# A change to a kernel

A Trainium2 kernel in raw Bass. Each change is traced through the code before it is run; then its result is given, and at the end why.

## The inputs

From the reference program:

~~~python
D_MODEL = 1024
BATCH = 1
SEQ = 256
DEPTH = 1
NSA_HEADS = 8
NSA_KV_GROUPS = 2
NSA_HPG = NSA_HEADS // NSA_KV_GROUPS
NSA_HEAD_DIM = 64
CMP_BLOCK = 32
CMP_STRIDE = 16
CMP_HIDDEN = 256
SLC_BLOCK = 64
SLC_TOPK = 16
WINDOW = 512
Q_BLOCK = 128
GDN_HEADS = 4
GDN_HEAD_DIM = 128
GDN_CONV = 4
GDN_CHUNK = 64
N_EXPERTS = 32
TOP_K = 4
D_EXPERT = 1024
SWIGLU_LIMIT = 7.0
SWIGLU_ALPHA = 1.702
MOE_ROW_BLOCK = 256
EPS = 1e-6
NEG = -1e30
NSA_WIDTH = NSA_HEADS * NSA_HEAD_DIM
NSA_KV_WIDTH = NSA_KV_GROUPS * NSA_HEAD_DIM
GDN_WIDTH = GDN_HEADS * GDN_HEAD_DIM
MIX_WIDTH = NSA_WIDTH + GDN_WIDTH
IN_SPLITS = (NSA_WIDTH, NSA_KV_WIDTH, NSA_KV_WIDTH, NSA_KV_WIDTH, NSA_KV_WIDTH, NSA_KV_WIDTH,
             NSA_KV_WIDTH, 3 * NSA_HEADS, 3 * GDN_WIDTH, GDN_WIDTH, GDN_HEADS, GDN_HEADS)
IN_WIDTH = sum(IN_SPLITS)
kernel_name = 'hybrid_nsa_gdn_moe_block'
~~~

The reference program's inputs, by name, type and shape:

~~~text
x: float32 [1, 256, 1024]
attn_norm_g: float32 [1, 1024]
w_in: float32 [1, 1024, 3360]
nsa_q_norm_g: float32 [1, 64]
nsa_kc_norm_g: float32 [1, 64]
nsa_ks_norm_g: float32 [1, 64]
nsa_kw_norm_g: float32 [1, 64]
cmp_k_pos: float32 [1, 32, 64]
cmp_k_w1: float32 [1, 2048, 256]
cmp_k_b1: float32 [1, 256]
cmp_k_w2: float32 [1, 256, 64]
cmp_k_b2: float32 [1, 64]
cmp_v_pos: float32 [1, 32, 64]
cmp_v_w1: float32 [1, 2048, 256]
cmp_v_b1: float32 [1, 256]
cmp_v_w2: float32 [1, 256, 64]
cmp_v_b2: float32 [1, 64]
nsa_out_norm_g: float32 [1, 512]
gdn_conv_w: float32 [1, 4, 1536]
gdn_a_log: float32 [1, 4]
gdn_dt_bias: float32 [1, 4]
gdn_out_norm_g: float32 [1, 128]
w_out: float32 [1, 1024, 1024]
ffn_norm_g: float32 [1, 1024]
router_w: float32 [1, 1024, 32]
router_b: float32 [1, 32]
exp_w_gate: float32 [1, 32, 1024, 1024]
exp_b_gate: float32 [1, 32, 1024]
exp_w_up: float32 [1, 32, 1024, 1024]
exp_b_up: float32 [1, 32, 1024]
exp_w_down: float32 [1, 32, 1024, 1024]
exp_b_down: float32 [1, 32, 1024]
~~~

## The kernel

This version passes the check below. Parts that the changes do not touch are left out, as marked.

~~~python
from contextlib import ExitStack
import concourse.bass as bass
from concourse import mybir
F32 = mybir.dt.float32
I32 = mybir.dt.int32
ACT = mybir.ActivationFunctionType
ALU = mybir.AluOpType
AX = mybir.AxisListType
P = 128
SEQ = 256
D = 1024
T2 = SEQ // P
KC = D // P
EPS = 1e-6
# ... lines 15 to 27 left out
HD = 128
# ... lines 29 to 32 left out
C_ONE = C_IO + CAP
# ... lines 34 to 50 left out
B_RB = B_GDN + HD
# ... lines 52 to 79 left out
def attn_steps():
    return [(t, b, g) for t in range(T2) for b in range(2) for g in range(2)]
PROJ = [("qkv", i) for i in QKV[1:]] + [("uz", t) for t in range(T2)]
def pe_front_order():
    j = [("hT", t, i) for t in range(T2) for i in range(2)]
    j += [("uc", t) for t in range(T2)] + [("vecT",)] + [("ub", t) for t in range(T2)]
    j += [("ua", 0), ("gc",), ("gb", 0), ("gb", 1), ("ua", 1)] + [("qkv", QKV[0]), ("qT", 0), ("kT", 0)]
    for i, (t, b, g) in enumerate(attn_steps()):
# ... lines 88 to 98 stand in the diff
        if i > 0:
            tt, bb, gg = attn_steps()[i - 1]
            j += [("pT", tt, bb, gg, s) for s in range(tt + 1)]
        if i < len(PROJ):
            j += [PROJ[i]]
    j += [("hid",), ("P", 1, 0), ("P", 1, 1), ("pT", 1, 1, 1, 0), ("pT", 1, 1, 1, 1)]
    fill = {1: [], 2: [("hidT",)], 3: [("cmp2",)], 4: [("kcT",)], 5: [], 6: [("pcT", 0)]}
    for lv in range(1, LEVELS):
# ... lines 107 to 128 left out
def hybrid_block(nc, a, out):
# ... lines 130 to 137 left out
    with ctx:
# ... lines 139 to 141 left out
        def sem(name):
            if name not in sems:
                sems[name] = ctx.enter_context(nc.semaphore(name))
            return sems[name]
# ... lines 146 to 157 left out
        vnew_ = tables[:, C_ONE + 3072:]
# ... lines 159 to 161 left out
        def at(name, lo, n):
            return ring[:, PLACE[REGIONS[name]] * 4096 + lo:PLACE[REGIONS[name]] * 4096 + lo + n]
# ... lines 164 to 174 left out
        vec = at("scan", 2048, P)
        gain = nsa[:, 3904:4928]
        gain2 = nsa[:, 0:1024]
        ident = marks[:, C_ID:C_ID + P]
        ones = cst[:, C_ONE:C_ONE + P]
        xt = x[:, :].rearrange("p (t d) -> p t d", t=T2)
        h = rA[:, :].rearrange("p (t d) -> p t d", t=T2)
# ... lines 182 to 187 stand in the diff
        kd = kgd[:, 512:1024].rearrange("p (h d) -> p h d", h=4)
        invT = [rC[:, 512 * t:512 * t + 512].rearrange("p (h s) -> p h s", h=4) for t in range(T2)]
        invU = [rC[:, 1024 + 512 * t:1536 + 512 * t].rearrange("p (h s) -> p h s", h=4) for t in range(T2)]
        invP = [rC[:, 2048 + 512 * t:2560 + 512 * t].rearrange("p (h s) -> p h s", h=4) for t in range(T2)]
        v4 = vn[:, :].rearrange("p (t h d) -> p t h d", t=T2, h=4)
        dec4 = dec[:, :].rearrange("p (t h c) -> p t h c", t=T2, h=4)
        qkm4 = dec4
        Lm = [qkn[:, :, 0:4, :], qkn[:, :, 4:8, :]]
# ... lines 196 to 199 left out
        vnew = vnew_[:, :].rearrange("p (t h e) -> p t h e", t=T2, h=4)
# ... lines 201 to 241 left out
        ssq = stat(16).rearrange("p (t n) -> p t n", t=T2)
        ssn = stat(24).rearrange("p (t n) -> p t n", t=T2)
        ssk = stat(1)
        sso = stat(8).rearrange("p (t n) -> p t n", t=T2)
# ... lines 246 to 293 left out
        def full(eng, job):
            eng.wait_ge(*signal_of(job))
            return ps[bank[job][0]]
        def read(ins, job):
            ins.then_inc(bank_read[bank[job][0]], 1)
        def copied(eng, job):
            b, n = bank[job]
            eng.wait_ge(bank_read[b], n + 1)
# ... lines 302 to 314 left out
        def bcast(ap, shape):
            return ap.to_broadcast(shape)
# ... lines 317 to 330 left out
        def _(sp):
            cols = {"q0": 1304, "q1": 1816, "q2": 2328, "b": 512, "a": 0, "z": 2840}
            def load(name):
# ... lines 334 to 340 left out
                elif name == "c":
                    sp.dma_start(v[:, :, 0:280], wi[:, :, 1024:1304]).then_inc(landed[s], 16)
                    sp.dma_start(v[:, :, 280:288], wi[:, :, 3352:3360]).then_inc(landed[s], 16)
                elif name in ("w1k", "w1v"):
# ... lines 345 to 347 left out
                elif name == "wo_gdn":
# ... lines 349 to 355 left out
            def row(lo, n, name, signal, part=(0, P), table=bc):
                sp.dma_start(table[part[0]:part[0] + part[1], lo:lo + n],
                             a[name][0].partition_broadcast(part[1])).then_inc(sem(signal), 16)
# ... lines 359 to 384 left out
            row(B_GDN, HD, "gdn_out_norm_g", "late_rows")
            row(B_RB, NE, "router_b", "late_rows")
            row(B_B1, 256, "cmp_k_b1", "late_rows", part=(0, 64), table=bcc)
            row(B_B1, 256, "cmp_v_b1", "late_rows", part=(64, 64), table=bcc)
# ... lines 389 to 401 left out
            def halves(r, turn, lo, hi):
                for j in range(lo, hi):
# ... lines 404 to 406 left out
            def chunks(r, turn, lo, hi):
                for j in range(lo, hi, 2):
# ... lines 409 to 443 left out
        def _(pe):
            order = iter(pe_front_order())
            def take(job):
                nxt = next(order)
                assert nxt == job, (nxt, job)
                b, n = bank[job]
                if n > 0:
                    pe.wait_ge(bank_read[b], n)
                return ps[b]
            def done(ins, job):
                ins.then_inc(signal_of(job)[0], 1)
            pe.wait_ge(sem("ident_landed"), 16)
            for t in range(T2):
                pe.wait_ge(sem("h_ready"), t + 1)
                for i in range(2):
                    o = take(("hT", t, i))
                    for c in range(4):
                        m = pe.transpose(o[:, c * P:(c + 1) * P], h[:, t, (4 * i + c) * P:(4 * i + c + 1) * P], ident)
                    done(m, ("hT", t, i))
            def natural(job, t, name, n):
# ... lines 464 to 466 left out
                copied(pe, ("hT", t, 0)), copied(pe, ("hT", t, 1))
                o = take((job, t))
# ... lines 469 to 471 left out
                done(m, (job, t))
            def qkv(i):
# ... lines 474 to 476 left out
                o = take(("qkv", i))
# ... lines 478 to 482 left out
                done(m, ("qkv", i))
            def turn4(job, cols):
                o = take(job)
                for hd in range(4):
                    m = pe.transpose(o[:, hd * P:(hd + 1) * P], cols(hd), ident)
                done(m, job)
            def heads(job, lhs, rhs):
                o = take(job)
                for hd in range(4):
                    n = len(lhs)
                    for i in range(n):
                        m = pe.matmul(o[:, hd * P:(hd + 1) * P], lhs[i][:, hd, :], rhs[i][:, hd, :],
                                      start=(i == 0), stop=(i == n - 1))
                done(m, job)
# ... lines 497 to 499 left out
            o = take(("vecT",))
            done(pe.transpose(o[:, 0:V_END], vec[0:V_END, :], ident[0:V_END, 0:V_END]), ("vecT",))
# ... lines 502 to 506 left out
            o = take(("gc",))
            for t in range(T2):
                m = pe.matmul(o[:, 4 * t:4 * t + 4], cst[:, C_TRI:C_TRI + P], gg[:, t, :], start=True, stop=True)
            done(m, ("gc",))
            for t in range(T2):
                o = take(("gb", t))
                for hd in range(4):
                    m = pe.matmul(o[:, hd * P:(hd + 1) * P], bcast(gg[:, t, hd:hd + 1], [P, P]),
                                  cst[:, C_TRI:C_TRI + P], start=True, stop=True)
                done(m, ("gb", t))
            natural("ua", 1, "a", 512)
            qkv(QKV[0])
            def turn_nsa(t):
                pe.wait_ge(sem("nrm_ready"), t + 1)
                turn4(("qT", t), lambda k: two_heads(nrm[:, t, 2 * k:2 * k + 2, :]))
                o = take(("kT", t))
                for b in range(2):
                    m = pe.transpose(o[:, b * P:(b + 1) * P], two_heads(nrm[:, t, 8 + 2 * b:10 + 2 * b, :]), ident)
                done(m, ("kT", t))
            def turn_nat(k):
# ... lines 527 to 539 stand in the diff
                t, b, g = steps[i]
                pe.wait_ge(sem("pr_ready"), i + 1)
                for s in range(t + 1):
                    turn4(("pT", t, b, g, s), lambda hh: pr[i % 2][:, hh, s * P:(s + 1) * P])
            def values(p):
                t, b, _ = steps[2 * p]
                for s in range(t + 1):
                    for g in range(2):
                        copied(pe, ("pT", t, b, g, s))
# ... lines 549 to 552 left out
            def cmp_hidden():
# ... lines 554 to 557 left out
                o = take(("hid",))
# ... lines 559 to 563 left out
                                          ringv(s).rearrange("p (j n) -> p j n", j=16)[:, 8 * hf + j, :],
                                          start=(j == 0), stop=(j == 7), skip_group_check=True)
                            if (v, hf, j) == (0, 1, 7):
                                m.then_inc(freed[sk], 1)
                done(m, ("hid",))
            turn_nsa(0)
            for i, (t, b, g) in enumerate(steps):
                if i == 3:
# ... lines 572 to 580 stand in the diff
                        for tt in range(T2):
                            m = pe.transpose(o[:, v * SEQ + tt * P:v * SEQ + (tt + 1) * P],
# ... lines 583 to 589 stand in the diff
                        pe.wait_ge(sem("U_ready"), tt + 1)
                        turn4(("T0", tt), lambda hd: invU[tt][:, hd, :])
                if (b, g) == (0, 0):
                    take(("OT", t))
                    copied(pe, ("qT", t)), copied(pe, ("kT", t))
                for k in range(2):
                    o = take(("s", t, b, g, k))
                    n = P * (t + 1)
                    m = pe.matmul(o[:, 0:2 * n], qT[:, 2 * g + k, t * P:(t + 1) * P], kbd[:, b, g, :, 0:n],
                                  start=True, stop=True)
                    done(m, ("s", t, b, g, k))
# ... lines 601 to 611 left out
            def level_input(lv, t):
                copied(pe, ("T0", t) if lv == 1 else ("TP", lv - 1, t))
# ... lines 614 to 618 left out
            def cmp_hidden_turned():
                pe.wait_ge(sem("hid_ready"), 1)
                o = take(("hidT",))
                for j in range(2):
                    m = pe.transpose(o[:, j * P:(j + 1) * P], hid[:, j * P:(j + 1) * P], ident)
                done(m, ("hidT",))
            def cmp_output():
                copied(pe, ("hidT",))
                pe.wait_ge(sem("w2_landed"), 32)
                o = take(("cmp2",))
# ... lines 629 to 632 left out
                done(m, ("cmp2",))
            def cmp_keys_turned():
                pe.wait_ge(sem("kcn_ready"), 1)
                o = take(("kcT",))
                done(pe.transpose(o[0:64, 0:64], kcn[0:64, :], ident[0:64, 0:64]), ("kcT",))
            def cmp_scores(t):
                copied(pe, ("kcT",))
                o = take(("sc", t))
# ... lines 641 to 643 left out
                done(m, ("sc", t))
            def cmp_weights(t):
                pe.wait_ge(sem("pc_ready"), t + 1)
                o = take(("pcT", t))
                for k in range(4):
                    m = pe.transpose(o[0:64, k * P:(k + 1) * P], two_heads(pc[:, k, :, :]), ident)
                done(m, ("pcT", t))
            def cmp_values(t):
                copied(pe, ("pcT", t))
                pe.wait_ge(sem("vc_ready"), 1)
                done(pe.matmul(ps[6 + t][:, :], vcb[0:64, :], pcT[0:64, :], start=False, stop=True,
                               skip_group_check=True), ("OT", t))
            for lv in range(1, LEVELS):
                if lv > 1:
                    for t in range(T2):
                        level_input(lv, t)
                        turn4(("UT", lv - 1, t), lambda hd: invT[t][:, hd, :])
                if lv == 2:
                    cmp_hidden_turned()
                elif lv == 3:
                    cmp_output()
                elif lv == 4:
                    cmp_keys_turned()
                elif lv == 6:
                    cmp_weights(0)
                for t in range(T2):
                    copied(pe, ("P", lv, t))
                    if lv > 1:
                        copied(pe, ("UT", lv - 1, t))
# ... lines 673 to 678 left out
                elif lv == 4:
                    cmp_scores(0)
                    cmp_scores(1)
            def token_norm(t):
                pe.wait_ge(sem("mixn_ready"), t + 1)
                copied(pe, ("OT", t))
                o = take(("ss", t))
                for k in range(4):
                    m = pe.matmul(o[:, 0:1], osq[:, t, k, :], ones[:, 0:1], start=(k == 0), stop=(k == 3))
                done(m, ("ss", t))
            def project(name, t, n):
                lo, sl = {"yg": (4, "wo_gdn"), "yn": (0, "wo_nsa")}[name]
# ... lines 691 to 693 left out
                if lo:
                    copied(pe, ("oT", t))
                else:
                    pe.wait_ge(sem("mixn_ready"), t + 1)
                o = take((name, t, n))
                for k in range(4):
                    m = pe.matmul(o[:, :], mixT[:, lo + k, t * P:(t + 1) * P], w[:, k, n * 512:(n + 1) * 512],
                                  start=(k == 0), stop=(k == 3))
                done(m, (name, t, n))
            def turn_gdn(t):
                pe.wait_ge(sem("og_ready"), t + 1)
                turn4(("oT", t), lambda hd: og[:, t, hd, :])
            def turn_x2(t, i):
                copied(pe, ("yg", t, i)), copied(pe, ("yn", t, i))
                turn4(("x2T", t, i), lambda c: xt[:, t, (4 * i + c) * P:(4 * i + c + 1) * P])
            def router(t):
                pe.wait_ge(sem("rw_ready"), 1)
                copied(pe, ("x2T", t, 0)), copied(pe, ("x2T", t, 1))
                o = take(("lg", t))
# ... lines 713 to 715 left out
                done(m, ("lg", t))
            copied(pe, ("PU", LEVELS - 1, 0))
            copied(pe, ("nat", 0, 2))
            heads(("uv",), [invU[0]], [v4[:, 0]])
            copied(pe, ("PU", LEVELS - 1, 1))
# ... lines 721 to 724 left out
            copied(pe, ("uv",))
# ... lines 726 to 729 left out
            copied(pe, ("s1",)), copied(pe, ("wT",)), copied(pe, ("nat", 1, 2))
            heads(("v1",), [invU[1], nwT], [v4[:, 1], S1])
# ... lines 732 to 736 left out
            copied(pe, ("v1",))
# ... lines 738 to 753 left out
            o = take(("pos",))
            pe.matmul(o[:, 0:NE], strict, chosen[:, 0, :], start=True, stop=True)
            pe.matmul(o[:, NE:3 * NE].rearrange("p (w n) -> p w n", w=2), ones,
                      bcast(chosen[:, 0:1, :], [P, 2, NE]), start=True, stop=False, skip_group_check=True)
            pe.wait_ge(sem("mask_ready"), T2)
            pe.matmul(o[:, NE:2 * NE], strict, chosen[:, 1, :], start=False, stop=True, skip_group_check=True)
            m = pe.matmul(o[:, 2 * NE:3 * NE], ones, chosen[:, 1, :], start=False, stop=True, skip_group_check=True)
            done(m, ("pos",))
# ... lines 762 to 791 left out
            def stream(o, r, turn, j0, lhs, opens=False, pieces=False):
                for j in (j0, j0 + 1):
# ... lines 794 to 797 left out
                    elif j < SINGLY or pieces and not apart:
# ... lines 799 to 869 left out
        def _(act):
            nchain = [0]
            def link(ins):
                nchain[0] += 1
                ins.then_inc(sem("act_chain"), 1)
                act.wait_ge(sem("act_chain"), nchain[0])
            def act_(o, i, f, **k):
                return nc.scalar.activation(o, i, f, **k)
            def copy(o, i):
                return nc.scalar.activation(o, i, ACT.Copy)
            def root(ap, wait, sqrt, n=1):
                act.wait_ge(sem(wait), n)
                act_(ap, ap, ACT.Sqrt).then_inc(sem(sqrt), 1)
            def evac(job, dst, src):
                for d_, s_ in zip(dst, src):
                    ins = copy(d_, s_)
                read(ins, job)
            def evac4(job, dst):
                o = full(act, job)
                evac(job, [dst], [o[:, :].rearrange("p (h d) -> p h d", h=4)])
            for t in range(T2):
                act.wait_ge(sem(f"x{t}_landed"), 16)
                act_(h[:, t, :], xt[:, t, :], ACT.Square, accum_out=ssx[:, t:t + 1]).then_inc(sem("ssx_ready"), 1)
                root(ssx[:, t:t + 1], "msx_ready", "rms_ready", t + 1)
            for t in range(T2):
                evac4(("hT", t, 0), hT[:, 0:4, t * P:(t + 1) * P])
# ... lines 896 to 903 left out
            link(act_(sc32, sc32, ACT.Exp))
            act_(eal, bc[:, B_AL:B_AL + 4], ACT.Exp).then_inc(sem("exp_ready"), 1)
            act.wait_ge(sem("sc1_ready"), 1)
            act_(gdt, sc32[:, :, 24:28], ACT.Ln).then_inc(sem("ln_ready"), 1)
# ... lines 908 to 912 left out
            act_(dec[:, :], dec[:, :], ACT.Exp)
            act_(qg, qg, ACT.Exp)
            act_(gcs[:, 1, :], gcs[:, 1, :], ACT.Exp)
            act_(glast, glast, ACT.Exp).then_inc(sem("decay_ready"), 1)
# ... lines 917 to 919 left out
            def silu(k):
                act.wait_ge(sem("conv_ready"), QKV.index(2 * k) + 2)
                for i in (2 * k, 2 * k + 1):
                    act_(cv[:, 2 * i:2 * i + 2, :], cv[:, 2 * i:2 * i + 2, :], ACT.Silu).then_inc(sem("silu_ready"), 1)
            def ev_nsa(t):
                o = full(act, ("qT", t))
                evac(("qT", t), [qT[:, :, t * P:(t + 1) * P]], [o[:, :].rearrange("p (k t) -> p k t", k=4)])
                act.wait_ge(sem("zeroed"), 1)
                o = full(act, ("kT", t))
                ov = o[:, 0:256].rearrange("p (b t) -> p b t", b=2)
                evac(("kT", t), [kbd[64 * p:64 * p + 64, :, g, p, t * P:(t + 1) * P] for g in range(2) for p in range(2)],
# ... lines 931 to 940 stand in the diff
                if i > 1:
                    act.wait_ge(sem("pT_used"), i // 2)
                for s in range(t + 1):
                    o = full(act, ("pT", t, b, g, s))
                    evac(("pT", t, b, g, s), [pT(t, g)[:, s, :]], [o[:, :]])
            for t in range(T2):
                o = full(act, ("ua", t))
                evac(("ua", t), [nrm[:, t, 0:8, :]], [o[:, :].rearrange("p (h d) -> p h d", h=8)])
                if t == 0:
                    root(ssn[:, 0, :], "ssn_ready", "sqn_ready")
            act.wait_ge(sem("cin_zeroed"), 1)
            ev_qkv(QKV[0])
            ev_nsa(0)
            root(ssn[:, 1, :], "ssn_ready", "sqn_ready", 2)
            for i, (t, b, g) in enumerate(steps):
                if i == 3:
# ... lines 957 to 964 stand in the diff
                    ov = o[:, :].rearrange("p (v t) -> p v t", v=2)
# ... lines 966 to 972 stand in the diff
                if i > 0:
                    ev_weights(i - 1)
                n = P * (t + 1)
                act.wait_ge(sem("max_ready"), i + 1)
                for hh in range(4):
                    ins = act_(pr[i % 2][:, hh, 0:n], pr[i % 2][:, hh, 0:n], ACT.Exp,
                               bias=mx[i % 2][:, hh:hh + 1], accum_out=den[i % 2][:, hh:hh + 1])
                ins.then_inc(sem("exp_done"), 1)
                if i == 2:
# ... lines 982 to 987 stand in the diff
                    name, j = PROJ[i]
                    if name == "qkv":
                        ev_qkv(j)
                    else:
                        o = full(act, ("uz", j))
# ... lines 993 to 1000 stand in the diff
            def ev_OT(t):
                o = full(act, ("OT", t))
                copy(oraw[:, t], o[:, :].rearrange("p (h n) -> p h n", h=4))
                read(act_(osq[:, t], o[:, :].rearrange("p (h n) -> p h n", h=4), ACT.Square), ("OT", t))
            for lv in range(1, LEVELS):
                if lv > 1:
                    for t in range(T2):
                        evac4(("P", lv, t), invP[t])
                        evac4(("UT", lv - 1, t), invU[t])
                if lv == 1:
                    copied(act, ("hid",))
                    act_(hid, hid, ACT.Gelu_apprx_tanh).then_inc(sem("hid_ready"), 1)
                elif lv == 2:
# ... lines 1014 to 1017 left out
                elif lv == 3:
                    root(ssk[0:64, :], "ssk_ready", "sqk_ready")
                elif lv == 4:
# ... lines 1021 to 1023 left out
                elif lv == 5:
                    for t in range(T2):
                        act.wait_ge(sem("smc_ready"), t + 1)
                        act_(smc[t], smc[t], ACT.Exp).then_inc(sem("ec_ready"), 1)
                elif lv == 6:
# ... lines 1029 to 1035 left out
            evac4(("s1",), S1)
            evac4(("o", 0), og[:, 0])
            ev_OT(0)
            ev_OT(1)
            root(sso[:, 0, :], "sso_ready", "sqo_ready", 1)
            root(rsn[:, 0:1], "rsn_ready", "rsn_sqrt", 1)
            root(rsn[:, 1:2], "rsn_ready", "rsn_sqrt", 2)
            evac4(("oT", 0), mixT[:, 4:8, 0:P])
            evac4(("o", 1), og[:, 1])
            root(sso[:, 1, :], "sso_ready", "sqo_ready", 2)
            evac4(("oT", 1), mixT[:, 4:8, P:2 * P])
            for t in range(T2):
                copied(act, ("yg", t, 1))
                act_(h2[:, t, :], xt[:, t, :], ACT.Square, accum_out=ssx2[:, t:t + 1]).then_inc(sem("ssx2_ready"), 1)
                for i in range(2):
                    evac4(("x2T", t, i), x2T[:, 4 * i:4 * i + 4, t * P:(t + 1) * P])
                root(ssx2[:, t:t + 1], "msx2_ready", "rms2_ready", t + 1)
# ... lines 1053 to 1056 left out
            act_(lg, lg, ACT.Exp).then_inc(sem("lge_ready"), 1)
# ... lines 1058 to 1065 left out
            def pair(r, turn, i, opens=False):
                it = r * PAIRS + turn * BODY + i
                for par in range(2):
# ... lines 1069 to 1071 left out
                    act_(m_sg, m_g, ACT.Sigmoid, scale=1.702).then_inc(sem("sg_ready"), 1)
# ... lines 1073 to 1102 left out
        def _(pool):
            nchain = [0]
            def link(ins):
                nchain[0] += 1
                ins.then_inc(sem("pool_chain"), 1)
                pool.wait_ge(sem("pool_chain"), nchain[0])
            G = nc.gpsimd
            told = {}
            def link_as(ins, name):
                told[name] = told.get(name, 0) + 1
                ins.then_inc(sem(name), 1)
                pool.wait_ge(sem(name), told[name])
            link_as(G.memset(cin[:, :, 0:3], 0.0), "cin_zeroed")
            for v in (vcb, kcb, pc):
                link(G.memset(v, 0.0))
            link_as(G.memset(kbd, 0.0), "zeroed")
            pool.wait_ge(sem("rw_landed"), 16)
            copied(pool, ("vecT",))
            rw8 = rw[:, :].rearrange("p (c n) -> p c n", c=KC)
            link_as(G.tensor_tensor(rw8, rw8, bcast(vT[:, V_FG:V_FG + 8].unsqueeze(2), [P, KC, NE]), ALU.mult), "rw_ready")
            pool.wait_ge(sem("decay_ready"), 1)
            pool.wait_ge(sem("kn_ready"), T2)
            link(G.tensor_tensor(kg, qkn[:, 1, 4:8, :], bcast(gcs[:, 1, :].unsqueeze(2), [P, 4, HD]), ALU.mult))
            link_as(G.tensor_tensor(kd, qkn[:, 0, 4:8, :], bcast(glast.unsqueeze(2), [P, 4, HD]), ALU.mult), "kgd_ready")
            pool.wait_ge(sem("const_landed"), 16)
            for lv in range(1, LEVELS):
                mask = bcast(cst[:, C_LV + (lv - 1) * P:C_LV + lv * P].unsqueeze(1), [P, 4, P])
# ... lines 1130 to 1138 stand in the diff
                    full(pool, ("uz", 1))
                    copied(pool, ("cmpT",))
                    for v in range(2):
                        link(G.memset(cx[:, v, :, :, NCMP:16], 0.0))
                    link(G.memset(hid, 0.0))
                    link(G.memset(hidT, 0.0))
                    for v in range(2):
                        for g in range(2):
                            pairs = cz[:, v, g, :].rearrange("p (c j i) -> p j c i", j=8, i=2)[:, :, :, 0]
                            for u in range(2):
                                rows = vT[:, V_POS + 16 * v + 8 * u:V_POS + 16 * v + 8 * u + 8].unsqueeze(2)
                                ins = G.tensor_tensor(cx[:, v, 8 * u:8 * u + 8, g, 0:NCMP],
                                                      pairs[:, :, u:u + NCMP], bcast(rows, [P, 8, NCMP]), ALU.add)
                                if (v, g, u) == (1, 1, 1):
                                    link_as(ins, "cx_ready")
# ... lines 1154 to 1160 stand in the diff
                    for t in range(T2):
                        copied(pool, ("uz", t))
                        link_as(G.tensor_tensor(z[:, t], z[:, t], bcast(bc[:, B_GDN:B_GDN + HD].unsqueeze(1), [P, 4, HD]),
                                                ALU.mult), "z_ready")
            for t in range(T2):
                copied(pool, ("OT", t))
                link_as(G.tensor_tensor(mixT[:, 0:4, t * P:(t + 1) * P], oraw[:, t],
                                        bcast(vT[:, V_OUTG:V_OUTG + 4].unsqueeze(2), [P, 4, P]), ALU.mult), "mixn_ready")
            pool.wait_ge(sem("gain2_landed"), 16)
            for t in range(T2):
                pool.wait_ge(sem("h2_scaled"), t + 1)
                link_as(G.tensor_tensor(place_of_runs(h2[:, t, :]), place_of_runs(h2[:, t, :]), rows_of_runs(gain2),
                                        ALU.mult), "h2_ready")
        @block.vector
        def _(dve):
            nchain = [0]
            V = nc.vector
            def link(ins):
                nchain[0] += 1
                ins.then_inc(sem("dve_chain"), 1)
                dve.wait_ge(sem("dve_chain"), nchain[0])
            told = {}
            def link_as(ins, name):
                told[name] = told.get(name, 0) + 1
                ins.then_inc(sem(name), 1)
                dve.wait_ge(sem(name), told[name])
            def link_read(ins, job):
                read(ins, job)
                copied(dve, job)
            def rstd(ap, n, wait, sqrt, name=None):
                link_as(V.tensor_scalar(ap, ap, 1.0 / n, EPS, ALU.mult, ALU.add), wait)
                dve.wait_ge(sem(sqrt), told[wait])
                if name:
                    link_as(V.reciprocal(ap, ap), name)
                else:
                    link(V.reciprocal(ap, ap))
            def h4(ap):
                return ap.rearrange("p (h s) -> p h s", h=4)
            for t in range(T2):
                dve.wait_ge(sem("ssx_ready"), t + 1)
                rstd(ssx[:, t:t + 1], D, "msx_ready", "rms_ready")
                dve.wait_ge(sem("gain_landed"), 16)
                link_as(V.scalar_tensor_tensor(out=h[:, t, :], in0=xt[:, t, :], scalar=ssx[:, t:t + 1], in1=gain,
# ... lines 1204 to 1207 left out
            def conv(i):
                copied(dve, ("qkv", i))
                for tap in range(4):
                    for u in range(2):
# ... lines 1212 to 1216 left out
                        else:
                            ins = V.scalar_tensor_tensor(out=cv[:, m, :], in0=src, scalar=w, in1=cv[:, m, :],
                                                         op0=ALU.mult, op1=ALU.add)
                    if tap < 3:
                        link(ins)
                    else:
                        link_as(ins, "conv_ready")
            dve.wait_ge(sem("const_landed"), 16)
            copied(dve, ("uc", 0)), copied(dve, ("uc", 1))
            dve.wait_ge(sem("decay_rows"), 32)
            link(V.tensor_tensor(gdt, uc[:, :, 152:156], bcast(bc[:, B_DT:B_DT + 4].unsqueeze(1), [P, T2, 4]), ALU.add))
# ... lines 1228 to 1230 left out
            link_as(V.tensor_scalar(gg, gdt, 0.0, None, ALU.max), "sc_ready")
            dve.wait_ge(sem("exp_ready"), 1)
            link_as(V.tensor_scalar(sc32, sc32, 1.0, None, ALU.add), "sc1_ready")
            dve.wait_ge(sem("ln_ready"), 1)
            link(V.tensor_tensor(gg, gg, gdt, ALU.add))
            link_as(V.scalar_tensor_tensor(out=gg, in0=gg, scalar=-1.0, in1=bcast(eal.unsqueeze(1), [P, T2, 4]),
                                        op0=ALU.mult, op1=ALU.mult), "g_ready")
            link(V.reciprocal(sc32, sc32))
            for t in range(T2):
                link(V.tensor_copy(bst4[:, t], bcast(sc32[:, t, 28:32].unsqueeze(2), [P, 4, P])))
                link(V.tensor_tensor(bst4[:, t], bst4[:, t],
                                     bcast(cst[:, C_STR:C_STR + P].unsqueeze(1), [P, 4, P]), ALU.mult))
            o = full(dve, ("gc",))
            link_read(V.tensor_copy(gcs, o[:, 0:8].rearrange("p (t n) -> p t n", t=T2)), ("gc",))
            for t in range(T2):
# ... lines 1246 to 1251 left out
                link_read(V.tensor_tensor(dec4[:, t], ov, bcast(cst[:, C_DM:C_DM + P].unsqueeze(1), [P, 4, P]), ALU.add), ("gb", t))
                link(V.tensor_tensor(dec4[:, t], dec4[:, t], bcast(gcs[:, t, :].unsqueeze(2), [P, 4, P]), ALU.subtract))
            link_as(V.tensor_tensor(glast, glast, gcs[:, 0, :], ALU.subtract), "gdiff_ready")
# ... lines 1255 to 1257 left out
            def nsa_norm(t):
                sq = vnew_[:, 0:768].rearrange("p (h d) -> p h d", h=12)
                copied(dve, ("ua", t))
                link(V.tensor_tensor(sq, nrm[:, t], nrm[:, t], ALU.mult))
                link(V.tensor_reduce(ssn[:, t, :], sq, AX.X, ALU.add))
                rstd(ssn[:, t, :], DH, "ssn_ready", "sqn_ready")
                link(V.tensor_tensor(nrm[:, t], nrm[:, t], bcast(ssn[:, t, :].unsqueeze(2), [P, 12, DH]), ALU.mult))
                dve.wait_ge(sem("gain_rows"), 48)
                for lo, n, row in ((0, 8, 0), (8, 2, 1), (10, 2, 2)):
                    gains = bc[:, B_G3 + row * DH:B_G3 + (row + 1) * DH].unsqueeze(1)
# ... lines 1268 to 1290 stand in the diff
            def step_scores(i):
                t, b, g = steps[i]
                n = P * (t + 1)
                p_ = pr[i % 2]
                if i > 1:
                    tt, bb, gg_ = steps[i - 2]
                    full(dve, ("pT", tt, bb, gg_, tt))
                mask = cst[:, C_CM + 2 * P - n:C_CM + 2 * P]
                for k in range(2):
                    o = full(dve, ("s", t, b, g, k))
                    link_read(V.scalar_tensor_tensor(out=p_[:, 2 * k:2 * k + 2, 0:n],
                                                     in0=o[:, 0:2 * n].rearrange("p (q s) -> p q s", q=2),
                                                     scalar=DH ** -0.5, in1=bcast(mask.unsqueeze(1), [P, 2, n]),
                                                     op0=ALU.mult, op1=ALU.add), ("s", t, b, g, k))
                link(V.tensor_reduce(mx[i % 2], p_[:, :, 0:n], AX.X, ALU.max))
                link_as(V.tensor_scalar(mx[i % 2], mx[i % 2], -1.0, None, ALU.mult), "max_ready")
            def step_weights(i):
# ... lines 1308 to 1311 left out
                link(V.reciprocal(d_, d_))
                link(V.tensor_tensor(d_, d_, gate(t, 1 + b)[:, 4 * g:4 * g + 4], ALU.mult))
                link_as(V.tensor_tensor(p_[:, :, 0:n], p_[:, :, 0:n], bcast(d_.unsqueeze(2), [P, 4, n]), ALU.mult), "pr_ready")
            nsa_norm(0)
            nsa_norm(1)
            for i in range(len(steps)):
                if i == 5:
                    for t in range(T2):
                        ov = h4(full(dve, ("kk", t))[:, :])
                        link_read(V.tensor_tensor(bst4[:, t], ov, bst4[:, t], ALU.mult), ("kk", t))
                elif i == 7:
                    for t in range(T2):
                        ov = h4(full(dve, ("qk", t))[:, :])
                        link_read(V.tensor_tensor(qkm4[:, t], ov, dec4[:, t], ALU.mult), ("qk", t))
                step_scores(i)
# ... lines 1327 to 1339 stand in the diff
                        link_as(V.tensor_tensor(invU[t], bcast(ident.unsqueeze(1), [P, 4, P]), m0, ALU.subtract), "U_ready")
                step_weights(i)
            def cmp_scores(t):
                ov = full(dve, ("sc", t))[:, 0:128].rearrange("p (h c) -> p h c", h=8)
                link_read(V.scalar_tensor_tensor(out=smc[t], in0=ov, scalar=DH ** -0.5,
                                                 in1=bcast(cst[:, C_CA + 16 * t:C_CA + 16 * t + 16].unsqueeze(1), [P, 8, 16]),
                                                 op0=ALU.mult, op1=ALU.add), ("sc", t))
                link(V.tensor_reduce(mc, smc[t], AX.X, ALU.max))
                link_as(V.tensor_tensor(smc[t], smc[t], bcast(mc.unsqueeze(2), [P, 8, 16]), ALU.subtract), "smc_ready")
            def cmp_weights(t):
                dve.wait_ge(sem("ec_ready"), t + 1)
                link(V.tensor_tensor(smc[t], smc[t], bcast(cst[:, C_CX + 16 * t:C_CX + 16 * t + 16].unsqueeze(1), [P, 8, 16]),
                                     ALU.mult))
                link(V.tensor_reduce(dc, smc[t], AX.X, ALU.add))
                link(V.tensor_scalar(dc, dc, 1e-30, None, ALU.max))
                link(V.reciprocal(dc, dc))
# ... lines 1356 to 1358 left out
                for g in range(2):
                    ins = V.tensor_tensor(pc[:, :, g, 0:16], smc[t][:, 4 * g:4 * g + 4, :],
                                          bcast(dc[:, 4 * g:4 * g + 4].unsqueeze(2), [P, 4, 16]), ALU.mult)
                link_as(ins, "pc_ready")
            for lv in range(1, LEVELS):
                if lv == 1:
                    dve.wait_ge(sem("late_rows"), 16 * LATE_ROWS)
                    o = full(dve, ("hid",))
                    for v in range(2):
                        r0 = 64 * v
                        link(V.tensor_tensor(hid[r0:r0 + 32, :], o[r0:r0 + 32, 0:256], bcc[r0:r0 + 32, B_B1:B_B1 + 256],
                                             ALU.add))
                    for v in range(2):
                        r0 = 64 * v
                        ins = V.tensor_tensor(hid[r0:r0 + 32, :], hid[r0:r0 + 32, :], o[r0 + 32:r0 + 64, 0:256], ALU.add)
                    link_read(ins, ("hid",))
                elif lv == 5:
                    cmp_scores(0)
                    cmp_scores(1)
                elif lv == 6:
                    cmp_weights(1)
                for t in range(T2):
                    if lv < LEVELS - 1:
                        tp = h4(full(dve, ("TP", lv, t))[:, :])
                        link_read(V.tensor_tensor(invT[t], invT[t], tp, ALU.subtract), ("TP", lv, t))
                    else:
                        pu = h4(full(dve, ("PU", lv, t))[:, :])
                        link_read(V.tensor_tensor(invU[t], invU[t], pu, ALU.subtract), ("PU", lv, t))
                if lv == 5:
                    cmp_weights(0)
                elif lv == 3:
                    o = full(dve, ("cmp2",))
                    link_read(V.tensor_tensor(kv2[0:64, :], o[0:64, 0:128], bcc[0:64, B_B2:B_B2 + 128], ALU.add), ("cmp2",))
                    link(V.tensor_tensor(kcn[0:64, :], kv2[0:64, 0:64], kv2[0:64, 0:64], ALU.mult))
                    link(V.tensor_reduce(ssk[0:64, :], kcn[0:64, :], AX.X, ALU.add))
                    rstd(ssk[0:64, :], DH, "ssk_ready", "sqk_ready")
                    link_as(V.scalar_tensor_tensor(out=kcn[0:64, :], in0=kv2[0:64, 0:64], scalar=ssk[0:64, :],
# ... lines 1396 to 1398 left out
                    link_as(ins, "vc_ready")
            def new_values(t, job):
                ov = h4(full(dve, job)[:, :])
                link_read(V.tensor_tensor(vnew[:, t], ov, bcast(sc32[:, t, 28:32].unsqueeze(2), [P, 4, HD]), ALU.mult), job)
            def nsa_rstd(t):
                o = full(dve, ("ss", t))
                link_read(V.tensor_copy(rsn[:, t:t + 1], o[:, 0:1]), ("ss", t))
                rstd(rsn[:, t:t + 1], 512, "rsn_ready", "rsn_sqrt")
            def gdn_squares(t):
                copied(dve, ("o", t))
# ... lines 1409 to 1415 stand in the diff
            def add_nsa(t, n):
                o = full(dve, ("yn", t, n))
                xs = xt[:, t, n * 512:(n + 1) * 512]
                link_read(V.scalar_tensor_tensor(out=xs, in0=o[:, :], scalar=rsn[:, t:t + 1], in1=xs,
                                                 op0=ALU.mult, op1=ALU.add), ("yn", t, n))
            def add_gdn(t, n):
                o = full(dve, ("yg", t, n))
                xs = xt[:, t, n * 512:(n + 1) * 512]
                link_read(V.tensor_tensor(xs, xs, o[:, :], ALU.add), ("yg", t, n))
            def second_rstd(t):
                dve.wait_ge(sem("ssx2_ready"), t + 1)
                rstd(ssx2[:, t:t + 1], D, "msx2_ready", "rms2_ready", "rstd2_ready")
            def logits(t):
                o = full(dve, ("lg", t))
                link_read(V.scalar_tensor_tensor(out=lg[:, t, :], in0=o[:, 0:NE], scalar=ssx2[:, t:t + 1],
                                                 in1=bc[:, B_RB:B_RB + NE], op0=ALU.mult, op1=ALU.add), ("lg", t))
            def choose(t):
                link(V.max(m8[:, t, :], lg[:, t, :]))
                thr = bcast(m8[:, t, 3:4], [P, NE])
                V.tensor_tensor(eq_[:, t, :], lg[:, t, :], thr, ALU.is_equal)
                link(V.tensor_tensor(gt_[:, t, :], lg[:, t, :], thr, ALU.is_gt))
                link(V.tensor_reduce(need[:, t:t + 1], gt_[:, t, :], AX.X, ALU.add))
                link(V.tensor_tensor_scan(cum[:, t, :], ones[:, 0:NE], eq_[:, t, :], need[:, t:t + 1], ALU.mult, ALU.add))
                link(V.scalar_tensor_tensor(out=eq_[:, t, :], in0=cum[:, t, :], scalar=4.0, in1=eq_[:, t, :],
                                            op0=ALU.is_le, op1=ALU.mult))
                link_as(V.tensor_tensor(chosen[:, t, :], gt_[:, t, :], eq_[:, t, :], ALU.add), "mask_ready")
# ... lines 1442 to 1465 left out
            link_as(V.tensor_tensor(lg, lg, bcast(m8[:, :, 0:1], [P, T2, NE]), ALU.subtract), "lgm_ready")
            o = full(dve, ("pos",))
            link(V.scalar_tensor_tensor(out=posm[:, :, 0:NE], in0=o[:, 0:64].rearrange("p (t n) -> p t n", t=T2),
                                        scalar=1.0, in1=chosen, op0=ALU.add, op1=ALU.mult))
            iota = marks[:, C_IO:C_IO + CAP]
            def select(buf, e):
# ... lines 1472 to 1474 left out
                V.tensor_tensor(m_eb[buf], bcast(marks[:, bass.ds(e + (C_ID + NE), 1)], [P, CAP]),
                                bcast(marks[:, bass.ds(e + (C_ID + 2 * NE), 1)], [P, CAP]), ALU.add)\
                    .then_inc(sem("eb_ready"), 1)
            def pair(r, turn, i, head=False):
                it = r * PAIRS + turn * BODY + i
                e0 = turn * (2 * BODY) + 2 * i
                for par in range(2):
# ... lines 1482 to 1498 left out
                    V.scalar_tensor_tensor(out=m_act.rearrange("p (c q) -> p q c", c=4),
                                           in0=m_uc.rearrange("p (q c) -> p q c", c=4), scalar=1.0,
                                           in1=m_gs.rearrange("p (q c) -> p q c", c=4), op0=ALU.add, op1=ALU.mult)\
# ... lines 1502 to 1506 left out
                for hf in range(2):
                    for t in range(T2):
                        dve.wait_ge(sem("scattered"), it * 4 + (2 * hf + t + 1))
                        xs = xt[:, t, 512 * hf:512 * hf + 512]
                        V.tensor_tensor(xs, xs, scatter_bank[hf][t][:, :], ALU.add).then_inc(sem("added"), 1)
            select(0, 0)
            link_read(V.tensor_reduce(cmax, full(dve, ("pos",))[:, 64:96], AX.X, ALU.max), ("pos",))
            link_as(V.tensor_copy(cnt_i[:, :], cmax), "counts_ready")
            dve.wait_ge(sem("lge_ready"), 1)
            link(V.tensor_tensor(lg, lg, chosen, ALU.mult))
            link(V.tensor_reduce(gsum, lg, AX.X, ALU.add))
            link(V.reciprocal(gsum, gsum))
            link(V.tensor_tensor(gates[:, :, 0:NE], lg, bcast(gsum.unsqueeze(2), [P, T2, NE]), ALU.mult))
# ... lines 1520 to 1524 left out
            with dve.Fori(1, ROUNDS) as r:
                with dve.If(most > r * CAP):
                    dve.wait_ge(sem("out_written"), (r + 3) * 16)
                    dve.wait_ge(sem("gathered"), r * (NE + 1))
                    V.tensor_scalar(posm, posm, float(-CAP), None, ALU.add).then_inc(sem("shifted"), 1)
# ... lines 1530 to 1553 left out
    for lv in range(1, LEVELS):
# ... lines 1555 to 1579 left out
~~~

## The check

Each version is built for the chip and then run in the instruction-level simulator with its race detector on. The run must end, and the outputs must be finite and agree with the reference within bounds. A version can fail by a data race, a semaphore race, a deadlock, NaN or inf, wrong values, a read of memory that it has not written, or a refusal by the build. The simulator fills memory that was never written with NaN and refuses most reads of bytes that still belong to an earlier tile.

## Change 1, to the kernel above

~~~diff
--- before.py
+++ after.py
@@ -88,11 +88,11 @@
         if i == 3:
             j += [("nat", 0, 1), ("nat", 1, 1), ("qT", 1), ("kT", 1)]
         elif i == 5:
-            j += [("xT", 0, 1), ("xT", 1, 1), ("kk", 0), ("kk", 1), ("nat", 0, 0), ("nat", 1, 0)]
+            j += [("xT", 0, 1), ("xT", 1, 1), ("kk", 0), ("kk", 1), ("qss",)]
         elif i == 6:
             j += [("cmpT",)]
         elif i == 7:
-            j += [("xT", 0, 0), ("xT", 1, 0), ("qk", 0), ("qk", 1), ("nat", 0, 2), ("nat", 1, 2), ("T0", 0), ("T0", 1)]
+            j += [("qk", 0), ("qk", 1), ("nat", 0, 2), ("nat", 1, 2), ("T0", 0), ("T0", 1)]
         if (b, g) == (0, 0):
             j += [("OT", t)]
         j += [("s", t, b, g, k) for k in range(2)]
@@ -182,6 +182,7 @@
         hT = rB[:, :].rearrange("p (c t) -> p c t", c=KC)
         cin = rC[:, :].rearrange("p (m t) -> p m t", m=12)
         cv = rD[:, :].rearrange("p (m t) -> p m t", m=12)
+        qsq = vnew_[:, :].rearrange("p (h t) -> p h t", h=4)
         qkn = rA[:, :].rearrange("p (t h d) -> p t h d", t=T2, h=8)
         qkT = rD[:, 0:2048].rearrange("p (h t) -> p h t", h=8)
         kg = kgd[:, 0:512].rearrange("p (h d) -> p h d", h=4)
@@ -527,13 +528,21 @@
                 pe.wait_ge(sem("silu_ready"), 2 * (QKV.index(2 * k) // 2 + 1))
                 for t in range(T2):
                     turn4(("nat", t, k), lambda hd: cv[:, 4 * k + hd, t * P:(t + 1) * P])
-            def turn_qk(k):
+            def turn_k():
                 for t in range(T2):
-                    pe.wait_ge(sem("kn_ready" if k else "qn_ready"), t + 1)
-                    turn4(("xT", t, k), lambda hd: qkn[:, t, 4 * k + hd, :])
+                    pe.wait_ge(sem("kn_ready"), t + 1)
+                    turn4(("xT", t, 1), lambda hd: qkn[:, t, 4 + hd, :])
+            def q_squares():
+                pe.wait_ge(sem("qsq_ready"), 1)
+                o = take(("qss",))
+                for t in range(T2):
+                    for hd in range(4):
+                        m = pe.matmul(o[:, 4 * t + hd:4 * t + hd + 1], qsq[:, hd, t * P:(t + 1) * P], ones[:, 0:1],
+                                      start=True, stop=True)
+                done(m, ("qss",))
             def products(name, lo):
                 for t in range(T2):
-                    copied(pe, ("xT", t, 1 - (lo == 0)))
+                    copied(pe, ("xT", t, 1))
                     heads((name, t), [qkT[:, 4:8, t * P:(t + 1) * P]], [qkT[:, lo:lo + 4, t * P:(t + 1) * P]])
             steps = attn_steps()
             def turn_weights(i):
@@ -572,9 +581,9 @@
                     turn_nat(1)
                     turn_nsa(1)
                 elif i == 5:
-                    turn_qk(1)
+                    turn_k()
                     products("kk", 4)
-                    turn_nat(0)
+                    q_squares()
                 elif i == 6:
                     o = take(("cmpT",))
                     for v in range(2):
@@ -583,7 +592,6 @@
                                              ub[:, tt, v * P:(v + 1) * P], ident)
                     done(m, ("cmpT",))
                 elif i == 7:
-                    turn_qk(0)
                     products("qk", 0)
                     turn_nat(2)
                     for tt in range(T2):
@@ -931,10 +939,10 @@
                      [ov[64 * g:64 * g + 64] for g in range(2) for p in range(2)])
             def ev_nat(k):
                 for t in range(T2):
-                    evac4(("nat", t, k), qkn[:, t, 4 * k:4 * k + 4, :] if k < 2 else v4[:, t])
-            def ev_qk(k):
+                    evac4(("nat", t, k), qkn[:, t, 4:8, :] if k == 1 else v4[:, t])
+            def ev_k():
                 for t in range(T2):
-                    evac4(("xT", t, k), qkT[:, 4 * k:4 * k + 4, t * P:(t + 1) * P])
+                    evac4(("xT", t, 1), qkT[:, 4:8, t * P:(t + 1) * P])
             steps = attn_steps()
             def ev_weights(i):
                 t, b, g = steps[i]
@@ -957,8 +965,7 @@
                     ev_nat(1)
                     ev_nsa(1)
                 elif i == 5:
-                    ev_qk(1)
-                    ev_nat(0)
+                    ev_k()
                 elif i == 6:
                     act.wait_ge(sem("conv_ready"), 6)
                     o = full(act, ("cmpT",))
@@ -966,7 +973,6 @@
                     evac(("cmpT",), [c_ for g_ in range(2) for c_ in (cz[0:64, :, g_, :], cz[64:128, :, g_, 0:SEQ - 1])],
                          [c_ for g_ in range(2) for c_ in (ov[64 * g_:64 * g_ + 64], ov[64 * g_:64 * g_ + 64, :, 1:SEQ])])
                 elif i == 7:
-                    ev_qk(0)
                     ev_nat(2)
                     for tt in range(T2):
                         evac4(("T0", tt), invT[tt])
@@ -982,6 +988,8 @@
                     silu(1)
                 elif i == 4:
                     silu(0)
+                    act.wait_ge(sem("silu_ready"), 4)
+                    act_(qsq, qkT[:, 0:4, :], ACT.Square).then_inc(sem("qsq_ready"), 1)
                 elif i == 6:
                     silu(2)
                 if i < len(PROJ):
@@ -993,8 +1001,6 @@
                         read(act_(z[:, j], o[:, :].rearrange("p (h d) -> p h d", h=4), ACT.Silu), ("uz", j))
                 if i == 3:
                     root(ssq[:, :, 4:8], "ssq_ready", "sqq_ready", 1)
-                elif i == 5:
-                    root(ssq[:, :, 0:4], "ssq_ready", "sqq_ready", 2)
             for t in range(T2):
                 evac4(("P", 1, t), invP[t])
             ev_weights(len(steps) - 1)
@@ -1130,9 +1136,7 @@
                 for t in range(T2):
                     if lv == 1:
                         copied(pool, ("kk", t))
-                    elif lv == 2:
-                        full(pool, ("xT", t, 0))
-                    else:
+                    elif lv > 2:
                         full(pool, ("P", lv - 2, t))
                     link_as(G.tensor_tensor(Lm[lv % 2][:, t], bst4[:, t], mask, ALU.mult), "Lm_ready")
                 if lv == 1:
@@ -1154,7 +1158,7 @@
                                 else:
                                     link(ins)
                 if lv == 2:
-                    copied(pool, ("xT", 1, 0))
+                    pool.wait_ge(sem("silu_ready"), 4)
                     link_as(G.tensor_tensor(qg, qg, qkT[:, 0:4, P:2 * P], ALU.mult), "qg_ready")
                 elif lv == 3:
                     pool.wait_ge(sem("late_rows"), 16 * LATE_ROWS)
@@ -1268,23 +1272,25 @@
                     ins = V.tensor_tensor(nrm[:, t, lo:lo + n, :], nrm[:, t, lo:lo + n, :], bcast(gains, [P, n, DH]),
                                           ALU.mult)
                 link_as(ins, "nrm_ready")
-            def l2_squares(k):
+            def l2_squares():
                 sq = vnew_[:, :].rearrange("p (t h d) -> p t h d", t=T2, h=4)
-                part = qkn[:, :, 4 * k:4 * k + 4, :]
-                copied(dve, ("nat", 0, k)), copied(dve, ("nat", 1, k))
+                part = qkn[:, :, 4:8, :]
+                copied(dve, ("nat", 0, 1)), copied(dve, ("nat", 1, 1))
                 link(V.tensor_tensor(sq, part, part, ALU.mult))
-                s_ = ssq[:, :, 4 * k:4 * k + 4]
+                s_ = ssq[:, :, 4:8]
                 link(V.tensor_reduce(s_, sq, AX.X, ALU.add))
-                c = 1.0 if k else float(HD)
-                link_as(V.tensor_scalar(s_, s_, c, c * EPS, ALU.mult, ALU.add), "ssq_ready")
-            def l2_scale(k):
-                s_ = ssq[:, :, 4 * k:4 * k + 4]
+                link_as(V.tensor_scalar(s_, s_, 1.0, EPS, ALU.mult, ALU.add), "ssq_ready")
+            def l2_scale():
+                s_ = ssq[:, :, 4:8]
                 dve.wait_ge(sem("sqq_ready"), told["ssq_ready"])
                 link(V.reciprocal(s_, s_))
                 for t in range(T2):
-                    part = qkn[:, t, 4 * k:4 * k + 4, :]
-                    link_as(V.tensor_tensor(part, part, bcast(s_[:, t, :].unsqueeze(2), [P, 4, HD]), ALU.mult),
-                            "kn_ready" if k else "qn_ready")
+                    part = qkn[:, t, 4:8, :]
+                    link_as(V.tensor_tensor(part, part, bcast(s_[:, t, :].unsqueeze(2), [P, 4, HD]), ALU.mult), "kn_ready")
+            def q_eps():
+                o = full(dve, ("qss",))
+                link_read(V.tensor_scalar(ssq[:, :, 0:4], o[:, 0:8].rearrange("p (t n) -> p t n", t=T2),
+                                          EPS * HD, EPS * EPS * HD, ALU.mult, ALU.add), ("qss",))
             def gate(t, b):
                 return sc32[:, t, 0:24].rearrange("p (h b) -> p h b", b=3)[:, :, b]
             steps = attn_steps()
@@ -1327,13 +1333,11 @@
                 if i < 6:
                     conv(QKV[i])
                 if i == 3:
-                    l2_squares(1)
+                    l2_squares()
                 elif i == 4:
-                    l2_scale(1)
-                elif i == 5:
-                    l2_squares(0)
+                    l2_scale()
                 elif i == 6:
-                    l2_scale(0)
+                    q_eps()
                     for t in range(T2):
                         m0 = vnew[:, t]
                         link(V.tensor_tensor(m0, bst4[:, t], bcast(cst[:, C_M0:C_M0 + P].unsqueeze(1), [P, 4, P]), ALU.mult))
@@ -1409,7 +1413,10 @@
                 link(V.tensor_tensor(osc[:, t], og[:, t], og[:, t], ALU.mult))
                 link(V.tensor_reduce(sso[:, t, :], osc[:, t], AX.X, ALU.add))
             def gdn_out(t):
-                rstd(sso[:, t, :], HD, "sso_ready", "sqo_ready")
+                link_as(V.scalar_tensor_tensor(out=sso[:, t, :], in0=sso[:, t, :], scalar=1.0 / HD, in1=ssq[:, t, 0:4],
+                                               op0=ALU.mult, op1=ALU.add), "sso_ready")
+                dve.wait_ge(sem("sqo_ready"), told["sso_ready"])
+                link(V.reciprocal(sso[:, t, :], sso[:, t, :]))
                 link(V.tensor_tensor(og[:, t], og[:, t], bcast(sso[:, t, :].unsqueeze(2), [P, 4, HD]), ALU.mult))
                 dve.wait_ge(sem("z_ready"), t + 1)
                 link_as(V.tensor_tensor(og[:, t], og[:, t], z[:, t], ALU.mult), "og_ready")
~~~

### Trace

1. The diff in order.
   - `pe_front_order`: removes ("nat",t,0) and ("xT",t,0), and adds one PSUM job ("qss",) at i=5.
   - `qsq`: a new view of `vnew_`, [P,4,256].
   - PE: `turn_qk` becomes `turn_k`. `q_squares` is new: it waits `qsq_ready` and makes eight one-column matmuls. `products` waits for xT(.,1) only.
   - PE loop: `q_squares()` replaces `turn_nat(0)`, and `turn_qk(0)` goes.
   - ACT: `ev_nat`, `ev_k`; evacuations of q go. At i=4 a Square goes from `qkT[:,0:4,:]` to `qsq`. The second root goes.
   - Pool: at lv=2 the wait on xT is dropped. `qg` waits `silu_ready` 4.
   - DVE: `l2_squares`/`l2_scale` serve k only. `q_eps` at i=6 reads qss into `ssq[:,:,0:4]`.
   - `gdn_out`: adds `ssq` in place of EPS.

2. Is the algebra right? The old q was divided by sqrt(128·(Σq²+EPS)). Call that divisor r; now o is r times larger. The old output o/sqrt(mean o²+EPS) equals o'/sqrt(mean o'²+EPS·r²). EPS·r² = `EPS * HD`·Σq² + `EPS * EPS * HD`, which `q_eps` computes. `gdn_out` forms sso/128 + that, then Sqrt and reciprocal. The products through `qg` and `qkT[:,0:4]` are linear in q. Closed.

3. Does `qkT[:,0:4,:]` hold q with no evacuation? `qkT = rD[:, 0:2048]` with h=8 gives 256 columns per head. `cv = rD` with m=12 is indexed in 256-column pieces too. `turn_nat(0)` used cv 0..3, which are the same bytes. silu(1) gives two increments of `silu_ready` and silu(0) two more, so 4 covers q. ACT waits 4 before Square; Pool waits 4 before `qg`. PE reads q in products("qk",0) at i=7, after `qsq_ready` at i=5, and that follows ACT's wait. Closed.

4. Who else touches `vnew_`? It is 1024 columns wide by the existing vnew view (2·4·128), and qsq needs 4·256 = 1024. DVE writes and reads sq there in `l2_squares()` at i=3, each step linked. ACT's Square at i=4 follows its wait `max_ready` 5, incremented by step_scores(4), which DVE reaches after i=3. DVE writes m0 into `vnew[:, t]` at i=6 after `full(dve, ("qss",))`. The Trainium skill states that MATMULs complete in program order, so the increment on the last of the eight covers all reads of qsq. Closed.

5. Is Pool safe at lv=2 without its wait? `Lm[0]` is `qkn[:,:,0:4,:]`, which q no longer uses. The older content of rA is h, read by the hT transposes. Pool already passed `copied(pool, ("kk", t))` at lv=1, whose producer is later than those transposes on PE. Lm[0] at lv=4 still waits for P at lv−2. Closed.

6. Are the new operands legal? Eight matmuls write separate columns 0..7 of one bank, each with start and stop. The skill's PSUM page says that first_mm clears bits over the bank but not data, and none of these accumulates onto another. K=128, M=128, N=1; the DVE read is [P,2,4]. `ones` lies in `cst`; its load and PE's wait on constants are in left-out lines. `ssq_ready` now gets one increment and `sqq_ready` one, with told = 1. Closed.

7. Does ("qss",) get its bank back in time? `take` does `pe.wait_ge(bank_read[b], n)`, so a later job in the same bank blocks PE until the earlier one is read. The OT accumulators stand in `ps[6 + t]`: OT0 opens at i=0 and OT1 at i=4, and both stay open until `ev_OT`, after the levels. At i=5 at most six banks, 0..5, are left for the remaining jobs. The map line is left out, but it assigned a new job name with no edit, which suits a generic turn through the order list.

8. PE order from qss, by hand. PROJ has five qkv entries, so PROJ[5] is uz 0. Step 5 has t=1, and pT of step 4 has two parts:
   - 0: qss
   - 1, 2: s5 k=0,1
   - 3, 4: pT4 s=0,1
   - 5: uz 0
   - 6: cmpT (first job of i=6)
   - 7, 8: s6 k=0,1

   With a turn of six banks, cmpT lands in the bank of qss. With fewer, an even earlier job does.

9. When is qss read? Only `q_eps()` reads it, under `elif i == 6`, and that stands after `step_scores(i)` in the DVE loop. step_scores(6) does `full(dve, ("s", t, b, g, k))` for step 6, whose matmuls PE issues after `take(("cmpT",))`. Thus PE at cmpT waits for the read of qss, and DVE waits for s6 before it reads qss. The s6 jobs come behind cmpT in PE's queue, and the PE stream cannot pass its own wait. Under a turn of six this is a closed cycle.

10. Did the former version meet the same shape? Its jobs at that place, nat(.,0), were read by ACT in `ev_nat(0)` at the head of i=5, before anything from i=6. kk is read by DVE at i=5 ahead of step_scores(5), and qk at i=7 ahead of step_scores(7). The old qk0 is followed six places later by s7 k=0, and DVE has read qk0 before asking for s7. So a turn of six was free of this cycle before, and qss is the job in these loops whose read moved a step late, behind scores that PE has yet to issue.

11. Can some other event release the bank? `bank_read[b]` rises by `read` on that bank's job alone, and for qss that is `link_read` in `q_eps`. ACT and Pool do not read qss. ACT at i=6 waits for cmpT through `full(act, ("cmpT",))`, so it stops too. Nothing else breaks the cycle.

12. Weighing. Algebra, the shared `vnew_` bytes and the aliasing of q close on printed lines. The remaining fault is the bank cycle between qss and cmpT. It does not depend on timing, only on the left-out bank map; at most six usable banks and a distance of exactly six make it the likely result. The forecast is a hang, with a pass possible only if the map spreads the jobs otherwise.

Verdict before the run: it deadlocks (chance of passing: 27 in 100).

### Result

The version deadlocked.

~~~text
DeadlockException: Deadlock detected!
simulate(): machine quiescent with 26 timeline(s) still parked — deadlock:
  core 0 I-4856: parked on SemWait { wait: SyncWait { sync_type: semaphore, id: 102, ant_name: Some("bank_full2"), wait_mode: sem_ge_imm, wait_value: Some(8), wait_reg: None }, receive_overhead_ns: 8 }
  core 0 I-5724: parked on SemWait { wait: SyncWait { sync_type: semaphore, id: 128, ant_name: Some("slot_freed2"), wait_mode: sem_ge_imm, wait_value: Some(2), wait_reg: None }, receive_overhead_ns: 8 }
  core 0 I-6117: parked on SemWait { wait: SyncWait { sync_type: semaphore, id: 103, ant_name: Some("bank_full3"), wait_mode: sem_ge_imm, wait_value: Some(7), wait_reg: None }, receive_overhead_ns: 7 }
  core 0 I-921: parked on SemWait { wait: SyncWait { sync_type: semaphore, id: 110, ant_name: Some("bank_read2"), wait_mode: sem_ge_imm, wait_value: Some(8), wait_reg: None }, receive_overhead_ns: 29 }
[cut]
~~~

## Trying a fix

Step 9 found this cycle. bank_read2 >= 8 fits PE at cmpT: six-bank counting puts qss and cmpT in bank 2. bank_full2 >= 8 and bank_full3 >= 7 are likely the waits for cmpT and s6 k=0. The list is cut.

~~~diff
--- before.py
+++ after.py
@@ -1337,6 +1337,7 @@
                 elif i == 4:
                     l2_scale()
+                elif i == 5:
+                    q_eps()
                 elif i == 6:
-                    q_eps()
                     for t in range(T2):
                         m0 = vnew[:, t]
~~~

At i=5 PE fills qss before s5, so after step_scores(5) the vector engine can read it without any job of i=6. cmpT then gets its bank. Columns 0:4 of ssq are written one step earlier, apart from the columns used for k, and m0 still follows the wait for qss. No count changes. The remaining risk is a race or deadlock in left-out lines that the early stop hid. Chance of passing: 84 in 100.

The patched version passed the check.

The pass confirms that reading qss in step 5 ends the deadlock. It tests neither the left-out bank map nor the try's guess at which jobs the waits on `bank_full2` and `bank_full3` are for. A plain count of the jobs in each bank would give 9 for cmpT and 9 for s6 k=0, not 8 and 7, and `signal_of`, which sets these values, is left out, so that guess stays open. The patched version was not run on a chip. The patch cures the fault and gives up nothing of the change: `step_scores(5)` already waits for matmuls that PE issues after qss. A call ahead of `step_scores(6)` would also break the cycle.

## Why change 1 failed

The deciding rule, a bank is retaken only after its read, is the code's own `pe.wait_ge(bank_read[b], n)`. Before the change, each job at this place was read ahead of any wait for a job of a later step, nat(.,0) by ACT and kk by DVE, so the same turn of banks closed no cycle. A chip running these waits would hang too; not run.

The trace in hindsight. Step 9 decided it, on the count of step 8: qss to cmpT is six places, and a recount with OT set aside gives 44 and 50, numbered from 0. Step 7 rested on the left-out bank map and inferred at most six banks; the wait in the message fits a turn of exactly six. Step 6 left the load of `ones` to unprinted lines; the pass of the patched version, which keeps those matmuls, raises no fault there in the simulator.

To carry over. When a job is added to a rotating set of PSUM banks, find the next job in its bank, and check that the engine that reads the added job reaches the read without first waiting, directly or through another engine, for that next job or for anything the producer issues behind it.
